# Two transformer layers with attention, convolution, pooling branches and feed-forward

A Trainium2 kernel in raw Bass, and a series of changes to it. Each change is traced through the code, then its result is given.

The kernel runs two layers over 256 context and 512 latent tokens, with separate instruction streams for the sync, pool, tensor, scalar and vector engines. In attention the tensor engine puts scores in `A[0]` and `A[1]`, the scalar engine takes `Exp` into two slots of `pr`, the vector engine normalises them, and the tensor engine transposes them into `B`. The scalar engine copies the transposed probabilities to a high part `ph`, the vector engine stores the remainder in `pl`, and `values` multiplies both with the split values into PSUM, from which `o_out` fills `o_raw`. Several SBUF regions are overlaid, so `pt1h` shares bytes with `ada_first` and `o_raw` shares bytes with `q_split`. Order comes mostly from `Tally` semaphores: a first build notes the count of each named mark, the second build waits for those counts, and `take` makes the tensor engine wait for the `"free"` mark of a PSUM buffer's last use.

## The inputs

The reference program's inputs, by name, type and shape:

~~~text
x: float32 [1, 512, 1024]
c: float32 [1, 1024]
ctx: float32 [1, 256, 1024]
c_ctx: float32 [1024]
w_ada: float32 [2, 1024, 6144]
b_ada: float32 [2, 6144]
g_pre1: float32 [2, 1024]
g_post1: float32 [2, 1024]
g_pre2: float32 [2, 1024]
g_post2: float32 [2, 1024]
w_in: float32 [2, 1024, 5376]
q_norm: float32 [2, 64]
k_norm: float32 [2, 64]
w_attn_o: float32 [2, 512, 1024]
pool_w: float32 [2, 4, 128, 128]
pool_scale: float32 [2, 512]
w_pool_o: float32 [2, 512, 1024]
conv_dw: float32 [2, 31, 512]
conv_b: float32 [2, 512]
conv_ln_g: float32 [2, 512]
conv_ln_b: float32 [2, 512]
w_conv_o: float32 [2, 512, 1024]
w_out: float32 [2, 1024, 1024]
w_ffn_in: float32 [2, 1024, 5632]
w_ffn_out: float32 [2, 2816, 1024]
~~~

## The kernel

This version passes the check below. Parts that the changes do not touch are left out, as marked.

~~~python
from contextlib import ExitStack, contextmanager
import numpy as np
import concourse.bass as bass
from concourse import mybir
F32 = mybir.dt.float32
F32R = mybir.dt.float32r
ACT = mybir.ActivationFunctionType
ALU = mybir.AluOpType
AX = mybir.AxisListType
P = 128
D = 1024
KT = D // P
CTX, LAT = 256, 512
T = CTX + LAT
LAYERS = 2
HD = 64
HEADS = 8
KV = 2
EPS = 1e-6
BR = 4
TAPS = 31
HALF = TAPS // 2
WIN = (2, 4, 8, 16)
D_FF = 2816
FT = D_FF // P
GROUPS = (8, 8, 6)
RING = 4
RAW = 2
ADA = 48
S_KV, S_Q, S_CONV, S_P0, S_POOL, S_P1, S_P2, S_OUT, S_FF = 0, 4, 8, 16, 32, 40, 56, 72, 80
FF_IN, FF_OUT = [], []
# ... lines 32 to 36 left out
SLABS = _s
POOL_ORDER = (("u", 3), ("u", 2), ("w", 3), ("u", 1), ("w", 2), ("u", 0), ("w", 1), ("w", 0))
ADA_PE, ADA_START = KT, 2 * KT
ADA_SLOTS = 6
ADA_STEPS = {}
# ... lines 42 to 48 left out
V_QN, V_KN, V_PS, V_DW = 80, 81, 82, 86
V_CB = V_DW + BR * TAPS
V_LG, V_LB = V_CB + BR, V_CB + 2 * BR
NV = V_LB + BR
C_ID, C_ONE, C_BLK, C_ROT, C_EDGE, C_COS, C_SIN = 0, 128, 256, 384, 512, 576, 576 + T
NC = C_SIN + T
TT = T // P
TOK = {"post1": 0, "post2": 0, "pre1": TT, "pre2": TT, "conv": 2 * TT, "k": 3 * TT, "q": 5 * TT}
NTOK = 5 * TT + TT * HEADS
GC, GL = HALF, HALF + CTX + HALF
GW = GL + LAT + HALF
CW = GW - 2 * HALF
UC, UL = 8, 8 + CTX + 8
UW = UL + LAT + 8
# ... lines 63 to 71 left out
def build(nc, io, known):
    noted, strides = {}, {}
    old_marks, old_strides = known
    class Tally:
        def __init__(self, name):
            self.name, self.sem, self.n = name, ctx.enter_context(nc.semaphore(name)), 0
            self.start, self.key, self.i = None, None, None
            tallies[name] = self
        def up(self, *name):
            self.n += 1
            if name:
                assert name not in noted, name
                noted[name] = (self.name, self.n, self.key)
            return self.sem, 1
        def ago(self, back=0):
            v = self.n - back
            if self.key is None:
                return self.sem, max(v, 1)
            return self.sem, self.i * old_strides.get((self.key, self.name), 0) + max(v, 1)
    tallies = {}
    def seen(*name, i=None, back=0):
        if name not in old_marks:
            assert not old_marks, name
            return tallies["rounded"].sem, 1
        tally, value, key = old_marks[name]
        if key is None or i is None:
            assert key is None or back == 0, name
            return tallies[tally].sem, value
        stride = old_strides[(key, tally)]
        return tallies[tally].sem, i * stride + (value - back * stride)
# ... lines 102 to 117 left out
    with ctx:
        def sb(name, shape, dt=F32):
            return ctx.enter_context(nc.sbuf_tensor(name, [P] + shape, dt))
        def overlay(name, size, *layouts):
            out = []
            for layout in layouts:
                with ExitStack() as open_:
                    for n, shape, dt in layout:
                        out.append(open_.enter_context(nc.sbuf_tensor(n, [P] + shape, dt)))
            sb(name, [size // 4])
            return out
        x, pt0h, pt0l, cg, cacc, ct, ml = overlay(
            "region_x", 4 * BR * (GW + CW) + 32,
            [("x", [KT, T], F32)],
            [("pt0h", [6, LAT], F32R), ("pt0l", [6, LAT], F32R)],
            [("conv_in", [BR, GW], F32), ("conv_acc", [BR, CW], F32)],
            [("conv_norm", [BR, T], F32)],
            [("merged_l", [KT, T], F32R)])
        pt1h, pt1l, acc, ada_first = overlay(
            "region_acc", 4 * KT * T,
            [("pt1h", [6, LAT], F32R), ("pt1l", [6, LAT], F32R)],
            [("acc", [KT, T], F32)],
            [("ada_first", [ADA_SLOTS, KT * P], F32)])
        half = 4 * KT * T
        (qs, kk, vh, vl, pr, o_raw, pad1, oh, ol, yph, ypl, dh, dl, pad2, ych, ycl, mh, midh, midl,
         ns) = overlay(
            "region_m", 2 * half,
            [("q_split", [HEADS, T], F32R), ("k_split", [2 * KV, T], F32R), ("v_h", [6, P], F32R),
             ("v_l", [6, P], F32R), ("probs", [2, T], F32)],
            [("o_raw", [BR, 2 * T], F32)],
            [("pad1", [half // 4], F32), ("o_h", [BR, T], F32R), ("o_l", [BR, T], F32R)],
            [("pool_h", [BR, T], F32R), ("pool_l", [BR, T], F32R), ("dev_h", [T], F32R),
# ... lines 150 to 158 left out
        t1, t2, t3 = (sb(n, [800]) for n in ("t1", "t2", "t3"))
        const = sb("const", [NC])
        vec = sb("vec", [LAYERS, NV])
        cvec, silu_c = sb("cvec", [KT, 2]), sb("silu_c", [KT, 2])
        c_row = sb("c_row", [2, D])
        mod = sb("mod", [LAYERS, ADA, 2])
        gain = sb("gain", [LAYERS, 4, KT, 2])
        ust = sb("unit_stats", [4, 16])
        token_rs = sb("token_rs", [NTOK])
        ps = ctx.enter_context(nc.psum_tensor("ps", [P, 8, 512], F32))
        psf = ps[:].rearrange("p b n -> p (b n)")
        A = [psf[:, 0:1024], psf[:, 1024:2048]]
        B = psf[:, 2048:3072]
        O = psf[:, 3072:3584]
        DD = psf[:, 3584:4096]
        OD, ODs = psf[:, 3072:4096], (O, DD)
        def token_sum(kind, c, n):
            c += 2048 if kind in ("post1", "post2", "conv") else 3072
            return psf[:, c:c + n]
        ident, ones = const[:, C_ID:C_ID + P], const[:, C_ONE:C_ONE + P]
        blk, rot = const[:, C_BLK:C_BLK + P], const[:, C_ROT:C_ROT + P]
        cos, sin = const[:, C_COS:C_COS + T], const[:, C_SIN:C_SIN + T]
        def sem(name):
            return ctx.enter_context(nc.semaphore(name))
        w_loaded = [sem(f"w_loaded{k}") for k in range(RAW)]
        ada_loaded = [sem(f"ada_loaded{k}") for k in range(2)]
        ada_first_loaded = [sem(f"ada_first_loaded{k}") for k in range(ADA_SLOTS)]
        const_loaded, c_row_loaded, x_stored, out_stored = (
            sem(n) for n in ("const_loaded", "c_row_loaded", "x_stored", "out_stored"))
        x_loaded = [sem(f"x_loaded{k}") for k in range(KT)]
        rounded, split, used = Tally("rounded"), sem("split"), sem("used")
# ... lines 190 to 194 left out
        act_out = Tally("act_out")
        dve_tmp = Tally("dve_tmp")
        dve_lo = Tally("dve_lo")
        dve_out = Tally("dve_out")
        pool_norm = Tally("pool_norm")
        dve_tap = Tally("dve_tap")
        def lo_of(ly):
            return 0 if ly == 0 else CTX
        def chunks(lo):
            return ([(0, CTX, 1)] if lo == 0 else []) + [(CTX, T, 0)]
        def at(w, c0, c1):
            return w[:, 256 + c0:256 + c1]
        def units(ly):
            out, b = [], 0
            for h in range(HEADS):
                for q0, nq, nk in ([(CTX, 2, T), (CTX + 2 * P, 2, T)] + ([(0, 1, CTX)] if ly == 0 else [])):
                    out += [(h, q0, nk, q, nq, b) for q in range(nq)]
                    b += 1
            return out
        def first_tile(n):
            return n // 2 + ADA_PE * (n % 2)
        def value_steps(us):
            todo, out = [], {}
            for u in range(2, len(us) + 2):
                if us[u - 2][3] == us[u - 2][4] - 1:
                    parts = 1 if us[u - 2][2] == CTX else 2
                    todo += [(u - 2, part, parts) for part in range(parts)]
                n = 1 if u < len(us) + 1 else len(todo)
                out[u], todo = todo[:n], todo[n:]
            return out
        def q_tiles(unit):
            return 2 if unit[2] == CTX else 1
        def pt(b):
            h, l = ((pt0h, pt0l), (pt1h, pt1l))[b % 4 // 2]
            c = 2 * P * (b % 2)
            return h[:, :, c:c + 2 * P], l[:, :, c:c + 2 * P]
        def q_scale(unit):
            h, q0, nk, q, nq, b = unit
            c = TOK["q"] + (q0 // P + q) * HEADS + h
            return token_rs[:, c:c + HEADS * (q_tiles(unit) - 1) + 1:HEADS]
        def by_key_tile(ap, unit):
            if q_tiles(unit) == 1:
                return ap.rearrange("p (k q) -> p k q", q=P)
            return ap.rearrange("p (r k q) -> p k r q", k=CTX // P, q=P)
        def key_rows(ap, unit):
            h, q0, nk, q, nq, b = unit
            n = q_tiles(unit) * P
            out = ap[:, 0:nk // P, q * n:(q + 1) * n]
            return out if n == P else out.rearrange("p k (r q) -> p k r q", q=P)
        pool_adds, pool_lows = (1, 4), (1, 3, 5)
        def square(k):
            return ns[:, (0, 1, 4, 5)[k % 4]]
        def norm_tile(n):
            return ns[:, (2, 3, 6)[n % 3]]
        block = ctx.enter_context(nc.Block())
        @block.sync
        def _(sp):
            eng_name[id(sp)] = "sp"
            total = LAYERS * SLABS
            def load(s, blocks, i=None):
                if s >= RAW or i is not None:
                    sp.wait_ge(split, s - RAW + 1 if i is None else i * RING + (s - RAW + 1))
                src = io["w"][s] if i is None else io["w"][bass.ds(i * RING + s, 1)].rearrange(
                    "a p n -> (a p) n")
                sp.dma_start(raw[:, s % RAW, 0:blocks * P], src[:, 0:blocks * P]).then_inc(
                    w_loaded[s % RAW], 16)
            def load_ada(k):
                if k >= ADA_START + 2:
                    sp.wait_ge(*seen("ada", k - 2))
                sp.dma_start(ada_raw[:, k % 2, :], io["ada"][k // ADA, k % ADA]).then_inc(ada_loaded[k % 2], 16)
            def load_run(a, b):
                s = a
                while s < b:
                    pat = [slab_blocks((s + k) % SLABS) for k in range(RING)]
                    n = 0
                    while s % RING == 0 and s + RING * (n + 1) <= b and pat == [
                            slab_blocks((s + RING * n + k) % SLABS) for k in range(RING)]:
                        n += 1
                    if n >= 2 and s >= RAW:
                        with sp.Fori(0, n) as i:
                            for k in range(RING):
# ... lines 276 to 300 left out
        def _(pool):
            eng_name[id(pool)] = "pool"
            def split_slab(s, i=None):
                pool.wait_ge(rounded.sem, s + 1 if i is None else i * RING + (s + 1))
                nc.gpsimd.tensor_tensor(wl[:, s % RING, :], raw[:, s % RAW, :], wh[:, s % RING, :],
                                        ALU.subtract).then_inc(split, 1)
            def split_run(a, b):
                n = (b - a) // RING
                if n:
                    with pool.Fori(0, n) as i:
                        for k in range(RING):
                            split_slab(a + k, i)
                for s in range(a + RING * n, b):
                    split_slab(s)
            def add_squares(ly, st, lo, k):
                pool.wait_ge(*seen("sq", ly, st, k))
                pool.wait_ge(*seen("sq", ly, st, k - 1))
                nc.gpsimd.tensor_tensor(square(k - 1)[:, lo:T], square(k - 1)[:, lo:T], square(k)[:, lo:T],
                                        ALU.add).then_inc(*pool_norm.up("sq2", ly, st, k - 1))
            def residual(ly, st, lo, reload, nxt=None):
                for k in range(KT):
                    if k in pool_adds:
# ... lines 323 to 325 left out
                        nc.gpsimd.tensor_tensor(x[:, k, lo:T], x[:, k, lo:T], norm_tile(k)[:, lo:T], ALU.add).then_inc(
                            *pool_norm.up("x", ly, st, k))
                    if k % 2 and nxt:
                        add_squares(*nxt, lo, k)
            def lows(ly, st, lo):
                for k in pool_lows:
                    pool.wait_ge(*seen("hh", ly, st, k))
                    nc.gpsimd.tensor_tensor(hl[:, k, lo:T], norm_tile(k)[:, lo:T], hh[:, k, lo:T],
                                            ALU.subtract).then_inc(*pool_norm.up("hl", ly, st, k))
# ... lines 335 to 352 left out
        def _(pe):
            eng_name[id(pe)] = "pe"
            last_use = {}
            def take(w, *name):
                if w in last_use:
                    pe.wait_ge(*seen("free", *last_use[w]))
                last_use[w] = name
# ... lines 360 to 389 left out
            def shift_tile(k):
                n = 2 * k
                pe.wait_ge(ada_first_loaded[n % ADA_SLOTS], 16 * (n // ADA_SLOTS + 1))
                for b in range(KT):
                    ins = nc.tensor.matmul(DD[:, 2 * k:2 * k + 2],
                                           ada_first[:, n % ADA_SLOTS, b * P:(b + 1) * P],
                                           silu_c[:, b, :], start=(b == 0), stop=(b == KT - 1))
                ins.then_inc(*ada_sum.up("ada", k))
            def sums(mat, src, cols, need, *name, w="B"):
                take(w, *name)
                pe.wait_ge(*seen(*need))
                for c0, c1, _ in cols:
                    ins = nc.tensor.matmul(at(B if w == "B" else OD, c0, c1), mat, src(c0, c1), start=True, stop=True)
                ins.then_inc(*pe_done.up(*name))
            def token_sums(src, lo, kind, start=True, stop=True):
                for t in range(lo // P, TT):
                    first, last = t == lo // P, t == TT - 1
                    ins = nc.tensor.matmul(token_sum(kind, TOK[kind] + t, 1), src[:, t * P:(t + 1) * P], ones[:, 0:1],
                                           start=start and first, stop=stop and last)
                return ins
            def head_sums(src, lo, col, per_tile):
                for t in range(lo // P, TT):
                    c = col + t * per_tile
                    ins = nc.tensor.matmul(token_sum("q", c, 2), src[:, t * P:(t + 1) * P],
                                           blk[:, 0:P:HD], start=True, stop=True)
                return ins
            def spread(lo, kind, *name, heads=1):
                take("B", "spread", *name)
                pe.wait_ge(*seen("rs", *name))
                rows = P // heads
                for t in range(lo // P, TT):
                    for h in range(heads):
                        c = TOK[kind] + t * heads + h
                        ins = nc.tensor.matmul(at(B, t * P, (t + 1) * P)[h * rows:(h + 1) * rows],
                                               token_rs[:, c:c + 1].to_broadcast([P, rows]), ident,
                                               start=True, stop=True)
                ins.then_inc(*pe_done.up("spread", *name))
            def square_sum(ly, st, lo, k):
                pe.wait_ge(*seen("sq2", ly, st, k))
                ins = token_sums(square(k), lo, st, start=(k == 0), stop=(k == KT - 2))
                ins.then_inc(*pe_done.up("sqsum", ly, st, k))
                noted[("stat", ly, st)] = noted[("sqsum", ly, st, k)]
            def t_cols(t):
                return lambda c0, c1: t[:, c0:c1]
# ... lines 434 to 440 left out
            for ly in range(LAYERS):
# ... lines 442 to 444 left out
                def pre_ready(k):
                    return seen("hl", ly, "pre1", k)
# ... lines 447 to 449 left out
                spread(0, "pre1", ly, "pre1")
                tiles = ["k", "v", "q0", "q1", "q2", "q3"]
                def finish(n):
                    c = full if n in "kv" else cols
                    if n == "v":
                        take("B", "vt", ly)
                        pe.wait_ge(*seen("vcopy", ly))
                        for k in range(6):
                            ins = nc.tensor.transpose(at(B, k * P, (k + 1) * P), t1[:, k * P:(k + 1) * P], ident)
                        ins.then_inc(*pe_done.up("vt", ly))
                    else:
                        pe.wait_ge(*seen("tsq", ly, n))
                        if "OD" in last_use:
                            pe.wait_ge(*seen("free", *last_use["OD"]))
                        col, per = (TOK["k"], 2) if n == "k" else (TOK["q"] + 2 * int(n[1]), HEADS)
                        head_sums(t1, c[0][0], col, per).then_inc(*pe_done.up("stat", ly, n))
                        sums(rot, t_cols(t2), c, ("free", "gemm", ly, n), "rot", ly, n, w="OD")
                        if n == "k":
                            spread(0, "k", ly, "k", heads=KV)
                for n, name in enumerate(tiles):
                    w = n % 2
                    take(w, "gemm", ly, name)
                    if name == "v":
                        s = s0 + S_KV
# ... lines 474 to 476 left out
                    if n:
                        finish(tiles[n - 1])
                take(0, "cgate", ly, 0)
                gemm(A[0], [(s0 + S_CONV, 8)], hh, hl, cols)
                finish(tiles[-1])
                take(1, "cval", ly, 0)
                gemm(A[1], [(s0 + S_CONV + 1, 8)], hh, hl, cols)
                us = units(ly)
                def scores(u):
                    h, q0, nk, q, nq, b = us[u]
                    take(u % 2, "scores", ly, u)
                    if u == 0:
                        pe.wait_ge(*seen("tile", ly, "k"))
                    if q == 0:
                        pe.wait_ge(*seen("tile", ly, f"q{h // 2}"))
                    pieces = ([(0, 0, CTX, 0), (0, CTX, T, CTX)] if nk == T else
                              [(r, 0, CTX, r * CTX) for r in range(2)])
                    for r, c0, c1, to in pieces:
                        for part in range(2):
                            t0 = q0 + (q + r) * P
                            ins = nc.tensor.matmul(
                                at(A[u % 2], to, to + c1 - c0), qs[:, h, t0:t0 + P],
                                kk[:, 2 * (h // 4) + part, c0:c1], start=(part == 0), stop=(part == 1))
                    ins.then_inc(*pe_done.up("scores", ly, u))
                def transposes(u):
                    h, q0, nk, q, nq, b = us[u]
                    take("B", "pt", ly, u)
                    pe.wait_ge(*seen("normed", ly, u))
                    for k in range(nk * q_tiles(us[u]) // P):
                        ins = nc.tensor.transpose(at(B, k * P, (k + 1) * P), pr[:, u % 2, k * P:(k + 1) * P], ident)
                    ins.then_inc(*pe_done.up("pt", ly, u))
                def values(u, part, parts):
                    h, q0, nk, q, nq, b = us[u]
                    if b == 0 and part == 0:
                        take("OD", "pvs", ly)
                        del last_use["OD"]
                    if part == 0:
                        take(("O", b % 2), "pv", ly, b)
                        if b == 0:
                            pe.wait_ge(*seen("tile", ly, "v"))
                        pe.wait_ge(*seen("free", "pt", ly, u))
                    ph, pl = pt(b)
                    d0 = HD * (h // 4)
                    share = nk // P // parts
                    for k in range(part * share, (part + 1) * share):
                        for n, (v, p) in enumerate(((vh, ph), (vh, pl), (vl, ph))):
                            ins = nc.tensor.matmul(ODs[b % 2][0:HD, 0:2 * P], v[:, k, d0:d0 + HD], p[:, k, :],
                                                   start=(k == 0 and n == 0), stop=(k == nk // P - 1 and n == 2))
                    if part == parts - 1:
                        ins.then_inc(*pe_done.up("pv", ly, b))
                scores(0)
                plan = value_steps(us)
                for u in range(len(us) + 2):
                    if u + 1 < len(us):
                        scores(u + 1)
                    if 1 <= u <= len(us):
                        transposes(u - 1)
                    for step in plan.get(u, ()):
                        values(*step)
                for j in range(1, BR):
                    s = s0 + S_CONV + 2 * j
                    take(0, "cgate", ly, j)
                    gemm(A[0], [(s, 8)], hh, hl, cols)
                    take(1, "cval", ly, j)
                    gemm(A[1], [(s + 1, 8)], hh, hl, cols)
                def branch(b, xh, xl, j, i=None, parity=0, ready=None):
                    s = s0 + (S_P0, S_P1, S_P2)[b] + (2 * j if i is None else 2 * parity)
                    gemm(A[0], [(s, 8)], hh, hl, cols, i)
                    if i is None:
                        take(1, "value", ly, b, j)
                    else:
                        pe.wait_ge(*seen("free", "value", ly, b, 1 - parity, i=i, back=1 - parity))
                    gemm(A[1], [(s + 1, 4)], xh, xl, cols, i, ready)
                def branch_loop(b, xh, xl, ready):
                    for w in range(2):
                        take(w, "gate" if w == 0 else "value", ly, b, 1)
                    pe.wait_ge(*ready)
                    with repeat(pe, KT // 2, ly, "branch", b) as i:
# ... lines 555 to 562 left out
                for n, (kind, g) in enumerate(POOL_ORDER):
                    s = s0 + S_POOL + n
                    if kind == "u":
                        take(0, "pin", ly, g)
                        gemm(A[0], [(s, 8)], hh, hl, cols)
                    else:
                        take(1, "pout", ly, g)
                        gemm(A[1], [(s, 1)], dh[:].rearrange("p (a t) -> p a t", a=1),
                             dl[:].rearrange("p (a t) -> p a t", a=1), cols,
                             k_ready=lambda k: seen("dl", ly, g))
                for j in range(KT):
# ... lines 574 to 578 left out
                    if j == 5:
                        spread(lo, "conv", ly, "conv")
                    take(0, "gate", ly, 1, j)
                    branch(1, yph, ypl, j, ready=(lambda k: seen("ypl", ly, k)) if j == 0 else None)
                branch_loop(2, ych, ycl, seen("ycl", ly, BR - 1))
# ... lines 584 to 586 left out
                for j in range(KT):
                    take(j % 2, "out", ly, j)
                    gemm(A[j % 2], [(s0 + S_OUT + j, 8)], mh, ml, cols,
                         k_ready=(lambda k: seen("ml", ly, k % 2, i=k // 2)) if j == 0 else None)
# ... lines 591 to 599 left out
                for g, nf in enumerate(GROUPS):
# ... lines 601 to 618 left out
                    for j in range(KT):
                        take(j % 2, "ffo", ly, g, j)
                        gemm(A[j % 2], [(s + j, nf)], midh, midl, cols,
                             k_ready=(lambda k: seen("midl", ly, g, k % 2, i=k // 2)) if j == 0 else None)
# ... lines 623 to 628 left out
        def _(act):
# ... lines 630 to 643 left out
            def rounds(s):
                while nxt[0] <= min(s, total - 1):
                    round_slab(nxt[0])
                    nxt[0] += 1
            def result_of(s, i=None):
                if i is None:
                    rounds(s + RING - 1)
                else:
                    round_slab(s + RING - 1, i)
                act.wait_ge(used, s + 1 if i is None else i * RING + (s + 1))
# ... lines 654 to 662 left out
            def root(kind, n, *name, scale=1.0):
                act.wait_ge(*seen("var", *name))
                buf = token_rs[:, TOK[kind]:TOK[kind] + n]
                nc.scalar.activation(buf, buf, ACT.Sqrt, scale=scale).then_inc(*act_tmp.up("rs", *name))
# ... lines 667 to 687 left out
            for n in range(2):
                nc.scalar.activation(psf[:, 1024 * n:1024 * (n + 1)], c_row[:, n, :], ACT.Tanh, scale=0.5).then_inc(
                    *act_tmp.up("c_tanh", n))
            for ly in range(LAYERS):
# ... lines 692 to 700 left out
                prev = None
                for n, name in enumerate(["k", "v", "q0", "q1", "q2", "q3"]):
                    w, l0 = A[n % 2], (0 if name in "kv" else lo)
                    result_of(s0 + (S_KV + 2, S_KV + 3, S_Q, S_Q + 1, S_Q + 2, S_Q + 3)[n])
# ... lines 705 to 730 left out
                            for p in range(2):
                                ins = nc.scalar.activation(qs[64 * p:64 * p + 64, 2 * j + p, l0:T],
                                                           t2[64 * p:64 * p + 64, l0:T], ACT.Copy)
                        ins.then_inc(*act_hi.up("hi", ly, name))
                    prev = name
                root("q", HEADS * TT, ly, "q", scale=1.0 / HD)
                result_of(s0 + S_CONV)
                act.wait_ge(*seen("stat", ly, "q3"))
                nc.scalar.activation(t1[:, lo:T], at(A[0], lo, T), ACT.Tanh, scale=0.5).then_inc(
                    *act_out.up("free", "cgate", ly, 0))
                result_of(s0 + S_CONV + 1)
                us = units(ly)
                act.wait_ge(*seen("tile", ly, "q3"))
                if ly:
                    act.wait_ge(x_stored, 16 * KT)
                def o_out(b, h, q0):
                    act.wait_ge(*seen("pv", ly, b))
                    p = 64 * (h % 2)
                    nc.scalar.activation(o_raw[p:p + 64, h // 2, q0:q0 + 2 * P], ODs[b % 2][0:HD, 0:2 * P],
                                         ACT.Copy).then_inc(*act_out.up("free", "pv", ly, b))
                plan = value_steps(us)
                for u in range(len(us) + 3):
                    if u < len(us):
                        h, q0, nk, q, nq, b = us[u]
                        act.wait_ge(*seen("negmax", ly, u))
                        if u >= 2:
                            act.wait_ge(*seen("pt", ly, u - 2))
                        n, c = q_tiles(us[u]), 2 * (u % 8)
                        for r in range(n):
                            nc.scalar.activation(pr[:, u % 2, r * nk:(r + 1) * nk],
                                                 at(A[u % 2], r * nk, (r + 1) * nk), ACT.Exp,
                                                 bias=ust[:, 1, c + r:c + r + 1], scale=q_scale(us[u])[:, r:r + 1],
                                                 accum_out=ust[:, 2, c + r:c + r + 1]).then_inc(
                                *(act_out.up("free", "scores", ly, u) if r == n - 1 else act_out.up()))
                    if 1 <= u <= len(us):
                        h, q0, nk, q, nq, b = us[u - 1]
                        act.wait_ge(*seen("pt", ly, u - 1))
                        if q == 0 and b >= 4:
                            act.wait_ge(*seen("pv", ly, b - 4))
                        ph = pt(b)[0]
                        nc.scalar.activation(key_rows(ph, us[u - 1]),
                                             by_key_tile(at(B, 0, nk * q_tiles(us[u - 1])), us[u - 1]),
                                             ACT.Copy).then_inc(*act_hi.up("pth", ly, u - 1))
                    for v, part, parts in plan.get(u - 1, ()):
                        if part == parts - 1:
                            h, q0, nk, q, nq, b = us[v]
                            o_out(b, h, q0)
                act.wait_ge(*act_out.ago())
                for j in range(BR):
                    nc.scalar.activation(oh[:, j, lo:T], o_raw[:, j, lo:T], ACT.Copy).then_inc(
                        *act_hi.up("oh", ly, j))
                for j in range(1, BR):
                    result_of(s0 + S_CONV + 2 * j)
                    act.wait_ge(*seen("free", "cval", ly, j - 1))
                    nc.scalar.activation(t1[:, lo:T], at(A[0], lo, T), ACT.Tanh, scale=0.5).then_inc(
                        *act_out.up("free", "cgate", ly, j))
                    result_of(s0 + S_CONV + 2 * j + 1)
                def branch_loop(b):
                    s = s0 + (S_P0, S_P2)[b // 2]
                    with repeat(act, KT // 2, ly, "branch", b) as i:
                        for c in range(2):
                            result_of(s + 2 * c, i)
# ... lines 793 to 834 left out
                def ln_sq():
                    for j in range(BR):
                        act.wait_ge(*seen("cc", ly, j))
                        if j >= 2:
                            act.wait_ge(*seen("cqadd", ly, j - 2))
                        nc.scalar.activation(cacc[:, 2 + j % 2, lo:T], ct[:, j, lo:T], ACT.Square).then_inc(
                            *act_tmp.up("csq", ly, j))
# ... lines 842 to 872 left out
                def y_out(j, w, scale, st):
                    if j >= 2:
                        act.wait_ge(*seen("yadd", ly, st, j - 2))
                    nc.scalar.activation((t1, t2)[j % 2][:, lo:T], at(w, lo, T), ACT.Square,
                                         scale=scale).then_inc(*act_tmp.up("ysq", ly, st, j))
                    nc.scalar.activation(acc[:, j, lo:T], at(w, lo, T), ACT.Copy, scale=scale).then_inc(
                        *act_out.up("free", "out", ly, j))
# ... lines 880 to 920 left out
                else:
                    for k in range(KT):
                        act.wait_ge(*seen("x", ly, "post2", k))
                        act.dma_start(io["out"][:, k, :], x[:, k, CTX:T]).then_inc(out_stored, 16)
                    act.wait_ge(out_stored, 16 * KT)
        @block.vector
        def _(dve):
            eng_name[id(dve)] = "dve"
            v = nc.vector
            def link(ins, tally, *name):
                ins.then_inc(*tally.up(*name))
                dve.wait_ge(*tally.ago())
            def variance(kind, first, cols, n, *name):
                dve.wait_ge(*seen("stat", *name))
                c = TOK[kind] + first
                buf = token_rs[:, c:c + cols]
                link(v.tensor_scalar(buf, token_sum(kind, c, cols), 1.0 / n, EPS, ALU.mult, ALU.add), dve_tmp)
                link(v.reciprocal(buf, buf), dve_tmp, "var", *name)
            def normalise(ly, st, lo, which, shift):
                dve.wait_ge(*seen("spread", ly, st))
                def low(k):
                    dve.wait_ge(*seen("hh", ly, st, k))
                    for c0, c1, s in chunks(lo):
                        ins = v.scalar_tensor_tensor(out=hl[:, k, c0:c1], in0=norm_tile(k)[:, c0:c1],
                                                     scalar=mod[:, ly, shift + k, s:s + 1], in1=hh[:, k, c0:c1],
                                                     op0=ALU.add, op1=ALU.subtract)
                        ins.then_inc(*(dve_lo.up("hl", ly, st, k) if s == 0 else dve_lo.up()))
# ... lines 948 to 1001 left out
            def ada_dots(k, tile, scratch):
                for s in range(2):
                    link(v.tensor_tensor_reduce(out=scratch, in0=tile, in1=c_row[:, s, :], scale=1.0, scalar=0.0,
                                                op0=ALU.mult, op1=ALU.add,
                                                accum_out=mod[:, k // ADA, k % ADA, s:s + 1]),
                         ada_dot, *(("ada", k) if s else ()))
            def ada_step(*step):
                if step not in ADA_STEPS:
                    return
                for k in (ADA_STEPS[step][0], ADA_STEPS[step][0] + 1):
                    dve.wait_ge(ada_loaded[k % 2], 16 * ((k - ADA_START) // 2 + 1))
                    ada_dots(k, ada_raw[:, k % 2, :], OD)
                    if k % KT == KT - 1:
                        modulation(k // ADA, k % ADA // KT)
# ... lines 1016 to 1022 left out
            for n in range(2):
                dve.wait_ge(*seen("c_tanh", n))
                link(v.scalar_tensor_tensor(out=c_row[:, n, :], in0=psf[:, 1024 * n:1024 * (n + 1)], scalar=1.0,
                                            in1=c_row[:, n, :], op0=ALU.add, op1=ALU.mult), dve_tmp)
                link(v.tensor_scalar(c_row[:, n, :], c_row[:, n, :], 0.5, None, ALU.mult), dve_tmp)
            for k in range(ADA_PE, ADA_START):
                n = 2 * (k - ADA_PE) + 1
                dve.wait_ge(ada_first_loaded[n % ADA_SLOTS], 16 * (n // ADA_SLOTS + 1))
                ada_dots(k, ada_first[:, n % ADA_SLOTS, :], psf[:, 0:1024])
            variance("pre1", 0, TT, D, 0, "pre1")
            modulation(0, 1)
            modulation(0, 0)
            for ly in range(LAYERS):
# ... lines 1036 to 1038 left out
                normalise(ly, "pre1", 0, 0, 0)
                for n, name in enumerate(["k", "v", "q0", "q1", "q2", "q3"]):
                    l0 = 0 if name in "kv" else lo
                    if name == "v":
# ... lines 1043 to 1049 left out
                    if name == "k":
                        variance("k", 0, 2 * TT, HD, ly, "k")
                    v.tensor_tensor(t3[:, l0:T], at(OD, l0, T), sin[:, l0:T], ALU.mult).then_inc(
                        *dve_out.up("free", "rot", ly, name))
                    link(v.tensor_tensor(t2[:, l0:T], t2[:, l0:T], cos[:, l0:T], ALU.mult), dve_tmp)
# ... lines 1055 to 1063 left out
                    for a in range(2):
                        if name == "k":
                            for p in range(2):
                                ins = v.tensor_tensor(kk[64 * p:64 * p + 64, 2 * a + 1, :], t2[64 * a:64 * a + 64, 0:T],
                                                      kk[64 * a:64 * a + 64, 2 * a, :], ALU.subtract)
                                ins.then_inc(*(dve_lo.up("tile", ly, name) if a and p else dve_lo.up()))
                        else:
                            j = int(name[1])
# ... lines 1072 to 1076 left out
                t0 = lo // P
                variance("q", t0 * HEADS, (TT - t0) * HEADS, HD, ly, "q")
                dve.wait_ge(*seen("free", "cgate", ly, 0))
                dve.wait_ge(used, s0 + S_CONV + 2)
# ... lines 1081 to 1083 left out
                for u in range(len(us) + 2):
                    if u < len(us):
                        h, q0, nk, q, nq, b = us[u]
                        n, c = q_tiles(us[u]), 2 * (u % 8)
                        dve.wait_ge(*seen("scores", ly, u))
                        link(v.reduce_max(ust[:, 0, c:c + n],
                                          at(A[u % 2], 0, n * nk).rearrange("p (r k) -> p r k", k=nk), AX.X), dve_tmp)
                        if u == 0:
                            dve.wait_ge(*seen("rs", ly, "q"))
                        v.scalar_tensor_tensor(out=ust[:, 1, c:c + n], in0=ust[:, 0, c:c + n], scalar=-1.0,
                                               in1=q_scale(us[u]), op0=ALU.mult, op1=ALU.mult).then_inc(
                            *dve_tmp.up("negmax", ly, u))
                    if 1 <= u <= len(us):
                        h, q0, nk, q, nq, b = us[u - 1]
                        n, c = q_tiles(us[u - 1]), 2 * ((u - 1) % 8)
                        dve.wait_ge(*seen("free", "scores", ly, u - 1))
                        link(v.reciprocal(ust[:, 3, c:c + n], ust[:, 2, c:c + n]), dve_tmp)
                        for r in range(n):
                            p_r = pr[:, (u - 1) % 2, r * nk:(r + 1) * nk]
                            v.tensor_scalar(p_r, p_r, ust[:, 3, c + r:c + r + 1], None, ALU.mult).then_inc(
                                *(dve_tmp.up("normed", ly, u - 1) if r == n - 1 else dve_tmp.up()))
                    if u >= 2:
                        h, q0, nk, q, nq, b = us[u - 2]
                        dve.wait_ge(*seen("pth", ly, u - 2))
                        ph, pl = pt(b)
                        v.tensor_tensor(key_rows(pl, us[u - 2]),
                                        by_key_tile(at(B, 0, nk * q_tiles(us[u - 2])), us[u - 2]),
                                        key_rows(ph, us[u - 2]), ALU.subtract).then_inc(
                            *dve_lo.up("free", "pt", ly, u - 2))
                for j in range(BR):
                    dve.wait_ge(*seen("oh", ly, j))
                    v.tensor_tensor(ol[:, j, lo:T], o_raw[:, j, lo:T], oh[:, j, lo:T], ALU.subtract).then_inc(
                        *dve_lo.up("ol", ly, j))
                a0 = 0 if lo == 0 else GL - HALF
                for p0, p1 in ([(0, GC)] if lo == 0 else []) + [(GL - HALF, GL), (GL + LAT, GW)]:
                    v.memset(cg[:, :, p0:p1], 0.0).then_inc(*dve_tmp.up())
                dve.wait_ge(*dve_tmp.ago())
                def tap(j, t, shift):
                    w = vec[:, ly, bass.ds(V_DW + j * TAPS + t, 1)]
                    src = cg[:, j, bass.ds(shift + a0, CW - a0)]
                    return v.scalar_tensor_tensor(out=cacc[:, j, a0:CW], in0=src, scalar=w,
                                                  in1=cacc[:, j, a0:CW], op0=ALU.mult, op1=ALU.add)
                FIRST = TAPS - 5 * (KT // 2)
# ... lines 1127 to 1174 left out
                dve.wait_ge(*dve_out.ago())
                link(v.memset(t1[:, UC + CTX:UL], 0.0), dve_tmp, "taps", ly)
                if lo == 0:
                    v.memset(t1[:, 0:UC], 0.0).then_inc(*dve_tmp.up())
# ... lines 1179 to 1218 left out
                def ln_sum():
                    dve.wait_ge(*seen("cy", ly, BR - 1))
                    link(v.tensor_tensor(ca[0], cy[0], cy[1], ALU.add), dve_tmp)
                    link(v.tensor_tensor(ca[0], ca[0], cy[2], ALU.add), dve_tmp)
                    link(v.tensor_tensor(ca[0], ca[0], cy[3], ALU.add), dve_tmp, "cysum", ly)
                def ln_centre():
                    dve.wait_ge(*seen("cmu", ly))
                    link(v.tensor_scalar(ca[1], at(B, lo, T), 1.0 / (BR * P), None, ALU.mult), dve_out,
                         "free", "cmu", ly)
                    for j in range(BR):
                        v.tensor_tensor(cy[j], cy[j], ca[1], ALU.subtract).then_inc(*dve_tmp.up("cc", ly, j))
                def ln_squares():
                    for j in range(BR):
                        dve.wait_ge(*seen("csq", ly, j))
                        ins = (v.tensor_copy(ca[0], ca[2]) if j == 0 else
                               v.tensor_tensor(ca[0], ca[0], ca[2 + j % 2], ALU.add))
                        link(ins, dve_tmp, "cqadd", ly, j)
                    noted[("cqsum", ly)] = noted[("cqadd", ly, BR - 1)]
                def ln_scale():
                    dve.wait_ge(*seen("spread", ly, "conv"))
                    for j in range(BR):
                        v.tensor_tensor(cy[j], cy[j], at(B, lo, T), ALU.mult).then_inc(*dve_tmp.up("cn", ly, j))
                    noted[("free", "spread", ly, "conv")] = noted[("cn", ly, BR - 1)]
# ... lines 1242 to 1313 left out
def program(nc, scratch, io):
    known = build(scratch[0], scratch[1], ({}, {}))
    build(nc, io, known)
# ... lines 1317 to 1320 left out
    def put(s, w, cols, k0=0, k1=KT):
        n = k1 - k0
        out[s, :, 0:n * P] = w[k0 * P:k1 * P, cols:cols + P].reshape(n, P, P).transpose(1, 0, 2).reshape(P, n * P)
# ... lines 1324 to 1375 left out
def kernel(**inputs):
# ... lines 1377 to 1379 left out
    def fm(v):
        return v.T.reshape(-1, P, v.shape[0]).transpose(1, 0, 2)
    def fv(v):
        return v.reshape(-1, P).T
# ... lines 1384 to 1406 left out
    def core():
        nc = Bacc("TRN2", target_bir_lowering=False, num_devices=1, dynamic_dma_scratch_size=1024)
        io = {k: nc.dram_tensor(f"in_{k}", v.shape, F32, kind="ExternalInput").ap() for k, v in arrays.items()}
        io["xs"] = nc.dram_tensor("x_between", (P, KT, T), F32).ap()
        io["out"] = nc.dram_tensor("out", (P, KT, LAT), F32, kind="ExternalOutput").ap()
        return nc, io
# ... lines 1413 to 1418 left out
~~~

## The check

Each version is built for the chip and then run in the instruction-level simulator with its race detector on. The run must end, and the outputs must be finite and agree with the reference within bounds. A version can fail by a data race (a PSUM bank conflict among them), a semaphore race, a deadlock, NaN or inf, wrong values, a read of memory that it has not written, or a refusal by the build. The simulator fills memory that was never written with NaN and refuses most reads of bytes that still belong to an earlier tile.

## Change 1, to the kernel above

~~~diff
--- before.py
+++ after.py
@@ -171,7 +171,7 @@
         B = psf[:, 2048:3072]
         O = psf[:, 3072:3584]
         DD = psf[:, 3584:4096]
-        OD, ODs = psf[:, 3072:4096], (O, DD)
+        OD = psf[:, 3072:4096]
         def token_sum(kind, c, n):
             c += 2048 if kind in ("post1", "post2", "conv") else 3072
             return psf[:, c:c + n]
@@ -207,7 +207,7 @@
         def units(ly):
             out, b = [], 0
             for h in range(HEADS):
-                for q0, nq, nk in ([(CTX, 2, T), (CTX + 2 * P, 2, T)] + ([(0, 1, CTX)] if ly == 0 else [])):
+                for q0, nq, nk in ([(CTX, 4, T)] + ([(0, 1, CTX)] if ly == 0 else [])):
                     out += [(h, q0, nk, q, nq, b) for q in range(nq)]
                     b += 1
             return out
@@ -217,17 +217,15 @@
             todo, out = [], {}
             for u in range(2, len(us) + 2):
                 if us[u - 2][3] == us[u - 2][4] - 1:
-                    parts = 1 if us[u - 2][2] == CTX else 2
+                    parts = 1 if us[u - 2][2] == CTX else 2 if us[-1][2] == CTX else 3
                     todo += [(u - 2, part, parts) for part in range(parts)]
                 n = 1 if u < len(us) + 1 else len(todo)
                 out[u], todo = todo[:n], todo[n:]
             return out
         def q_tiles(unit):
             return 2 if unit[2] == CTX else 1
-        def pt(b):
-            h, l = ((pt0h, pt0l), (pt1h, pt1l))[b % 4 // 2]
-            c = 2 * P * (b % 2)
-            return h[:, :, c:c + 2 * P], l[:, :, c:c + 2 * P]
+        def q_width(unit):
+            return unit[4] * q_tiles(unit) * P
         def q_scale(unit):
             h, q0, nk, q, nq, b = unit
             c = TOK["q"] + (q0 // P + q) * HEADS + h
@@ -511,16 +509,16 @@
                         take("OD", "pvs", ly)
                         del last_use["OD"]
                     if part == 0:
-                        take(("O", b % 2), "pv", ly, b)
+                        take("O", "pv", ly, b)
                         if b == 0:
                             pe.wait_ge(*seen("tile", ly, "v"))
                         pe.wait_ge(*seen("free", "pt", ly, u))
-                    ph, pl = pt(b)
+                    ph, pl = ((pt0h, pt0l), (pt1h, pt1l))[b % 2]
                     d0 = HD * (h // 4)
-                    share = nk // P // parts
+                    share, width = nk // P // parts, q_width(us[u])
                     for k in range(part * share, (part + 1) * share):
                         for n, (v, p) in enumerate(((vh, ph), (vh, pl), (vl, ph))):
-                            ins = nc.tensor.matmul(ODs[b % 2][0:HD, 0:2 * P], v[:, k, d0:d0 + HD], p[:, k, :],
+                            ins = nc.tensor.matmul(O[0:HD, 0:width], v[:, k, d0:d0 + HD], p[:, k, 0:width],
                                                    start=(k == 0 and n == 0), stop=(k == nk // P - 1 and n == 2))
                     if part == parts - 1:
                         ins.then_inc(*pe_done.up("pv", ly, b))
@@ -743,10 +741,10 @@
                 act.wait_ge(*seen("tile", ly, "q3"))
                 if ly:
                     act.wait_ge(x_stored, 16 * KT)
-                def o_out(b, h, q0):
+                def o_out(b, h, q0, width):
                     act.wait_ge(*seen("pv", ly, b))
                     p = 64 * (h % 2)
-                    nc.scalar.activation(o_raw[p:p + 64, h // 2, q0:q0 + 2 * P], ODs[b % 2][0:HD, 0:2 * P],
+                    nc.scalar.activation(o_raw[p:p + 64, h // 2, q0:q0 + width], O[0:HD, 0:width],
                                          ACT.Copy).then_inc(*act_out.up("free", "pv", ly, b))
                 plan = value_steps(us)
                 for u in range(len(us) + 3):
@@ -765,16 +763,16 @@
                     if 1 <= u <= len(us):
                         h, q0, nk, q, nq, b = us[u - 1]
                         act.wait_ge(*seen("pt", ly, u - 1))
-                        if q == 0 and b >= 4:
-                            act.wait_ge(*seen("pv", ly, b - 4))
-                        ph = pt(b)[0]
-                        nc.scalar.activation(key_rows(ph, us[u - 1]),
-                                             by_key_tile(at(B, 0, nk * q_tiles(us[u - 1])), us[u - 1]),
+                        if q == 0 and b >= 2:
+                            act.wait_ge(*seen("pv", ly, b - 2))
+                        ph = (pt0h, pt1h)[b % 2]
+                        nc.scalar.activation(ph[:, 0:nk // P, q * P:(q + 1) * P],
+                                             at(B, 0, nk).rearrange("p (k q) -> p k q", q=P),
                                              ACT.Copy).then_inc(*act_hi.up("pth", ly, u - 1))
                     for v, part, parts in plan.get(u - 1, ()):
                         if part == parts - 1:
                             h, q0, nk, q, nq, b = us[v]
-                            o_out(b, h, q0)
+                            o_out(b, h, q0, nq)
                 act.wait_ge(*act_out.ago())
                 for j in range(BR):
                     nc.scalar.activation(oh[:, j, lo:T], o_raw[:, j, lo:T], ACT.Copy).then_inc(
@@ -1105,7 +1103,7 @@
                     if u >= 2:
                         h, q0, nk, q, nq, b = us[u - 2]
                         dve.wait_ge(*seen("pth", ly, u - 2))
-                        ph, pl = pt(b)
+                        ph, pl = ((pt0h, pt0l), (pt1h, pt1l))[b % 2]
                         v.tensor_tensor(key_rows(pl, us[u - 2]),
                                         by_key_tile(at(B, 0, nk * q_tiles(us[u - 2])), us[u - 2]),
                                         key_rows(ph, us[u - 2]), ALU.subtract).then_inc(
~~~

The change processes four latent query tiles per attention batch, accumulates every batch in `O`, alternates `pt0h`/`pt0l` with `pt1h`/`pt1l` by `b % 2`, passes `nq` as the width to `o_out`, and copies `at(B, 0, nk)` into `ph`. Two things are to be checked: whether `o_out` fills every `o_raw` column read later, and whether each `ph` column read for a context unit holds that unit's transposed probabilities.

The call `o_out(b, h, q0, nq)` passes a number of units: 4 for a latent batch, 1 for a context batch. The copy writes 4 of 512 columns at `q0` 256, or 1 of 256 at `q0` 0. The later `oh[:, j, lo:T]` copy reads `o_raw[:, j, 0:768]` in layer 0, including columns that still hold `q_split`. This is a fault, but ACT reads `o_raw` only after all 43 passes of its unit loop.

Head 0's context unit is unit 4, batch 1, so `ph` is `pt1h`; batch 0 used `pt0h`. ACT writes `ph[:, 0:nk // P, q * P:(q + 1) * P]` with `nk` 256 and `q` 0: two key rows, columns 0:128. After `"pth"`, the vector subtraction reads `key_rows(ph, us[u - 2])` with `n` 256, columns 0:256 of both rows. Columns 128:256 lie inside slot 0 of `ada_first`, which `region_acc` overlays.

`transposes(5)` waits for that subtraction's `"free", "pt"` mark, and ACT's pass 6 waits for `"pt"` of unit 5. The vector read of `pt1h` therefore comes first and hits another tile's bytes.

Verdict: it reads memory that it has not written, or goes out of bounds.

Result: the version read memory that it had not written, or went out of bounds.

~~~text
RuntimeError: Attempt to read data for sbuf tensor pt1h (id: 14) accessed memory that's potentially conflicting with
  - ada_first (line 126, 
~~~

## Change 2, to the kernel above

~~~diff
--- before.py
+++ after.py
@@ -171,7 +171,7 @@
         B = psf[:, 2048:3072]
         O = psf[:, 3072:3584]
         DD = psf[:, 3584:4096]
-        OD, ODs = psf[:, 3072:4096], (O, DD)
+        OD = psf[:, 3072:4096]
         def token_sum(kind, c, n):
             c += 2048 if kind in ("post1", "post2", "conv") else 3072
             return psf[:, c:c + n]
@@ -207,7 +207,7 @@
         def units(ly):
             out, b = [], 0
             for h in range(HEADS):
-                for q0, nq, nk in ([(CTX, 2, T), (CTX + 2 * P, 2, T)] + ([(0, 1, CTX)] if ly == 0 else [])):
+                for q0, nq, nk in ([(CTX, 4, T)] + ([(0, 1, CTX)] if ly == 0 else [])):
                     out += [(h, q0, nk, q, nq, b) for q in range(nq)]
                     b += 1
             return out
@@ -217,17 +217,15 @@
             todo, out = [], {}
             for u in range(2, len(us) + 2):
                 if us[u - 2][3] == us[u - 2][4] - 1:
-                    parts = 1 if us[u - 2][2] == CTX else 2
+                    parts = 1 if us[u - 2][2] == CTX else 2 if us[-1][2] == CTX else 3
                     todo += [(u - 2, part, parts) for part in range(parts)]
                 n = 1 if u < len(us) + 1 else len(todo)
                 out[u], todo = todo[:n], todo[n:]
             return out
         def q_tiles(unit):
             return 2 if unit[2] == CTX else 1
-        def pt(b):
-            h, l = ((pt0h, pt0l), (pt1h, pt1l))[b % 4 // 2]
-            c = 2 * P * (b % 2)
-            return h[:, :, c:c + 2 * P], l[:, :, c:c + 2 * P]
+        def q_width(unit):
+            return unit[4] * q_tiles(unit) * P
         def q_scale(unit):
             h, q0, nk, q, nq, b = unit
             c = TOK["q"] + (q0 // P + q) * HEADS + h
@@ -511,16 +509,16 @@
                         take("OD", "pvs", ly)
                         del last_use["OD"]
                     if part == 0:
-                        take(("O", b % 2), "pv", ly, b)
+                        take("O", "pv", ly, b)
                         if b == 0:
                             pe.wait_ge(*seen("tile", ly, "v"))
                         pe.wait_ge(*seen("free", "pt", ly, u))
-                    ph, pl = pt(b)
+                    ph, pl = ((pt0h, pt0l), (pt1h, pt1l))[b % 2]
                     d0 = HD * (h // 4)
-                    share = nk // P // parts
+                    share, width = nk // P // parts, q_width(us[u])
                     for k in range(part * share, (part + 1) * share):
                         for n, (v, p) in enumerate(((vh, ph), (vh, pl), (vl, ph))):
-                            ins = nc.tensor.matmul(ODs[b % 2][0:HD, 0:2 * P], v[:, k, d0:d0 + HD], p[:, k, :],
+                            ins = nc.tensor.matmul(O[0:HD, 0:width], v[:, k, d0:d0 + HD], p[:, k, 0:width],
                                                    start=(k == 0 and n == 0), stop=(k == nk // P - 1 and n == 2))
                     if part == parts - 1:
                         ins.then_inc(*pe_done.up("pv", ly, b))
@@ -743,10 +741,10 @@
                 act.wait_ge(*seen("tile", ly, "q3"))
                 if ly:
                     act.wait_ge(x_stored, 16 * KT)
-                def o_out(b, h, q0):
+                def o_out(b, h, q0, width):
                     act.wait_ge(*seen("pv", ly, b))
                     p = 64 * (h % 2)
-                    nc.scalar.activation(o_raw[p:p + 64, h // 2, q0:q0 + 2 * P], ODs[b % 2][0:HD, 0:2 * P],
+                    nc.scalar.activation(o_raw[p:p + 64, h // 2, q0:q0 + width], O[0:HD, 0:width],
                                          ACT.Copy).then_inc(*act_out.up("free", "pv", ly, b))
                 plan = value_steps(us)
                 for u in range(len(us) + 3):
@@ -765,16 +763,16 @@
                     if 1 <= u <= len(us):
                         h, q0, nk, q, nq, b = us[u - 1]
                         act.wait_ge(*seen("pt", ly, u - 1))
-                        if q == 0 and b >= 4:
-                            act.wait_ge(*seen("pv", ly, b - 4))
-                        ph = pt(b)[0]
+                        if q == 0 and b >= 2:
+                            act.wait_ge(*seen("pv", ly, b - 2))
+                        ph = (pt0h, pt1h)[b % 2]
                         nc.scalar.activation(key_rows(ph, us[u - 1]),
                                              by_key_tile(at(B, 0, nk * q_tiles(us[u - 1])), us[u - 1]),
                                              ACT.Copy).then_inc(*act_hi.up("pth", ly, u - 1))
                     for v, part, parts in plan.get(u - 1, ()):
                         if part == parts - 1:
                             h, q0, nk, q, nq, b = us[v]
-                            o_out(b, h, q0)
+                            o_out(b, h, q0, q_width(us[v]))
                 act.wait_ge(*act_out.ago())
                 for j in range(BR):
                     nc.scalar.activation(oh[:, j, lo:T], o_raw[:, j, lo:T], ACT.Copy).then_inc(
@@ -1105,7 +1103,7 @@
                     if u >= 2:
                         h, q0, nk, q, nq, b = us[u - 2]
                         dve.wait_ge(*seen("pth", ly, u - 2))
-                        ph, pl = pt(b)
+                        ph, pl = ((pt0h, pt0l), (pt1h, pt1l))[b % 2]
                         v.tensor_tensor(key_rows(pl, us[u - 2]),
                                         by_key_tile(at(B, 0, nk * q_tiles(us[u - 2])), us[u - 2]),
                                         key_rows(ph, us[u - 2]), ALU.subtract).then_inc(
~~~

The change processes four latent query tiles per attention batch, accumulates every batch in `O` at a width from `q_width`, and alternates `pt0h`/`pt0l` with `pt1h`/`pt1l` by `b % 2`. Two things are to be checked: whether batch `b - 2`'s `values` matmuls finish before its `ph` and `pl` are rewritten, and whether `O` is copied to `o_raw` before the next batch starts, without a cycle of waits.

In `values`, `"pv"` sits on the last matmul of the last part. The Trainium skill's TensorE page states that matmuls complete in program order, so the mark covers every read of the batch's pair. At `q == 0` of batch `b`, ACT waits for `"pv"` of `b - 2` before it writes `ph`, and the vector engine writes `pl` only after that unit's `"pth"`. Both rewrites follow the matmuls, and 4 × 128 columns fit `LAT`.

`take("O", "pv", ly, b)` waits for the previous `"free", "pv"`, raised by the `o_out` copy. In layer 0, batch 2h-2 has its two parts in PE steps 5h and 5h+1. Ahead of the second stands `transposes(5h)`, which needs `"pth"` of unit 5h-1 from ACT step 5h; ACT's wait for that `"pv"` comes in step 5h+1.

For h up to 7, the context part in PE step 5h+2 needs `o_out` in ACT step 5h+2, which needs `transposes(5h+1)`, issued ahead of that part; the last context part, in PE step 41, needs `o_out` in ACT step 42, where no transposes are left. In layer 1, `"pv"` of `b - 2` comes in PE step 4b-1, ahead of ACT step 4b+1. No circle closes.

Verdict: it passes the check.

Result: the version passed the check.

## Change 3, on top of change 2

~~~diff
--- before.py
+++ after.py
@@ -217,7 +217,7 @@
             todo, out = [], {}
             for u in range(2, len(us) + 2):
                 if us[u - 2][3] == us[u - 2][4] - 1:
-                    parts = 1 if us[u - 2][2] == CTX else 2 if us[-1][2] == CTX else 3
+                    parts = 1 if us[u - 2][2] == CTX else 3
                     todo += [(u - 2, part, parts) for part in range(parts)]
                 n = 1 if u < len(us) + 1 else len(todo)
                 out[u], todo = todo[:n], todo[n:]
~~~

The change makes `value_steps` split every latent batch into three parts in both layers, where layer 0 used two. Two things are to be checked: whether the parts cover all six key tiles as one accumulation in `O`, and whether layer 0's resulting order lets each `"pv"` and its `"free"` mark arrive before the waits on `O` and the `pt0h`/`pt1h` pairs that need them, without a deadlock.

A latent batch has `nk // P` = 6 key tiles, and `share` is 6 // 3 = 2, so the parts take tiles 0–1, 2–3 and 4–5. `start` is true only at `k == 0 and n == 0`, and `stop` only at `k` 5. The scores and transposes issued between parts go to `A` and `B`, which are other banks. The 18 matmuls form one accumulation in `O`.

In layer 0, units 0–3 are batch 0, unit 4 is batch 1, and unit 5 opens batch 2 on `pt0h` again. Unit 3 closes batch 0, so `plan` puts its parts in PE steps 5, 6 and 7, and only step 7 raises `"pv"` of batch 0. Step 7 issues `scores(8)`, then `transposes(6)`, then that part.

`transposes(6)` stops in `take("B", ...)` for `"free", "pt"` of unit 5. The vector subtraction that raises it waits for `"pth"` of unit 5. ACT's copy for unit 5, in its step 6, has `q == 0` and `b` 2 and first waits for `"pv"` of batch 0. PE holds that batch at 12 of 18 matmuls behind `transposes(6)`. The circle is closed.

Verdict: it deadlocks.

Result: the version deadlocked.

~~~text
DeadlockException: Deadlock detected!
simulate(): machine quiescent with 19 timeline(s) still parked — deadlock:
  core 0 I-12289: parked on SemWait { wait: SyncWait { sync_type: semaphore, id: 129, ant_name: Some("act_hi"), wait_mode: sem_ge_imm, wait_value: Some(20), wait_reg: None }, receive_overhead_ns: 7 }
  core 0 I-12291: parked on DeviceAcquire { device: Engine { engine: DVE, component: WAIT_STAGE }, role: OTHER, parts: DeviceParts { mask: 65535, mode: 0 } }
  core 0 I-12293: parked on DeviceAcquire { device: Engine { engine: DVE, component: WAIT_STAGE }, role: OTHER, parts: DeviceParts { mask: 65535, mode: 0 } }
  core 0 I-12295: parked on DeviceAcquire { device: Engine { engine: DVE, component: WAIT_STAGE }, role: OTHER, parts: DeviceParts { mask: 65535, mode: 0 } }
[cut]
~~~
